# A change to a kernel

A Trainium2 kernel in Tile. Each change is traced through the code before it is run; then its result is given, and at the end why.

## The inputs

From the reference program:

~~~python
D_MODEL = 1024
BATCH = 1
SEQ = 256
DEPTH = 2
CHUNK = 64
Q_BLOCK = 128
N_MIXERS = 2
EPS = 1e-6
MLA_HEADS = 16
MLA_NOPE = 64
MLA_ROPE = 32
MLA_V = 64
MLA_Q_LORA = 384
MLA_KV_LORA = 256
MLA_IN = MLA_Q_LORA + MLA_KV_LORA + MLA_ROPE
ROPE_THETA = 10000.0
SSM_EXPAND = 2
D_INNER = SSM_EXPAND * D_MODEL
SSM_HEADDIM = 64
SSM_HEADS = D_INNER // SSM_HEADDIM
SSM_GROUPS = 4
SSM_HPG = SSM_HEADS // SSM_GROUPS
SSM_STATE = 128
SSM_CONV = 4
SSM_CHUNK = CHUNK
CONV_DIM = D_INNER + 2 * SSM_GROUPS * SSM_STATE
SSM_IN = D_INNER + CONV_DIM + SSM_HEADS
D_FF = 2816
N_EXPERTS = 8
TOP_K = 2
D_EXPERT = 2816
kernel_name = "hybrid_mla_mamba2_moe_adaln_stream"
~~~

The reference program's inputs, by name, type and shape:

~~~text
x: float32 [1, 256, 1024]
c: float32 [1, 1024]
positions: int32 [1, 256]
ada_w: float32 [2, 1024, 6144]
ada_b: float32 [2, 6144]
norm_g: float32 [2, 2, 1024]
mla_w_in: float32 [1, 1024, 672]
mla_q_norm: float32 [1, 384]
mla_kv_norm: float32 [1, 256]
mla_w_uq: float32 [1, 384, 1536]
mla_w_ukv: float32 [1, 256, 2048]
mla_w_out: float32 [1, 1024, 1024]
ssm_w_in: float32 [1, 1024, 5152]
ssm_conv_w: float32 [1, 4, 3072]
ssm_conv_b: float32 [1, 3072]
ssm_dt_bias: float32 [1, 32]
ssm_a_log: float32 [1, 32]
ssm_d: float32 [1, 32]
ssm_norm: float32 [1, 2048]
ssm_w_out: float32 [1, 2048, 1024]
ffn_w_gate: float32 [1, 1024, 2816]
ffn_w_up: float32 [1, 1024, 2816]
ffn_w_down: float32 [1, 2816, 1024]
moe_w_router: float32 [1, 1024, 8]
moe_w_gate: float32 [1, 8, 1024, 2816]
moe_w_up: float32 [1, 8, 1024, 2816]
moe_w_down: float32 [1, 8, 2816, 1024]
final_norm: float32 [1024]
~~~

## The kernel

This version passes the check below. Parts that the changes do not touch are left out, as marked.

~~~python
import math
from contextlib import ExitStack
import numpy as np
import concourse.bass as bass
import concourse.tile as tile
from concourse import mybir
from concourse.bass import ds
from concourse._compat import with_exitstack
F32 = mybir.dt.float32
F32R = mybir.dt.float32r
I32 = mybir.dt.int32
U32 = mybir.dt.uint32
AF = mybir.ActivationFunctionType
ALU = mybir.AluOpType
AX = mybir.AxisListType
PSUM = bass.MemoryType.PSUM
P = 128
S = 256
D = 1024
DC = D // P
EPS = 1e-6
NH, NOPE, ROPE, VD = 16, 64, 32, 64
QL, KVL = 384, 256
DFF = 2816
DI = 2048
SH, SHD, SG, SN = 32, 64, 4, 128
HPG = SH // SG
NE = 8
ATT_SCALE = (NOPE + ROPE) ** -0.5
NEG = -1.0e30
MAGIC = 12582912.0
C_ID, C_FREQ, C_V, C_U, C_IOTA, C_ROT = 0, 128, 129, 257, 385, 514
NCONST = 642
NMORE = 2
# ... lines 35 to 47 left out
def rows(ap, n, off=0):
    return bass.AP(tensor=ap.tensor, offset=ap.offset + off, ap=[[P, n], [1, P]])
def bcast(ap, n, off=0, parts=P):
    return bass.AP(tensor=ap.tensor, offset=ap.offset + off, ap=[[0, parts], [1, n]])
@with_exitstack
def body(ctx: ExitStack, tc, x, c, positions, ada_w, ada_b, norm_g,
# ... lines 54 to 58 left out
    V, A, PE, G, SP = nc.vector, nc.scalar, nc.tensor, nc.gpsimd, nc.sync
    per = ctx.enter_context(tc.tile_pool(name="per", bufs=1, side="left"))
    rawp = ctx.enter_context(tc.tile_pool(name="rawp", bufs=8, side="left"))
    hlp = ctx.enter_context(tc.tile_pool(name="hlp", bufs=4, side="left"))
    xctx = ctx.enter_context(ExitStack())
    px = xctx.enter_context(tc.tile_pool(name="px", bufs=1, side="right"))
    dctx = ctx.enter_context(ExitStack())
    pd = dctx.enter_context(tc.tile_pool(name="pd", bufs=1, side="right"))
    nrm = dctx.enter_context(tc.tile_pool(name="nrm", bufs=2, side="right"))
    def scoped(ectx, name, bufs=1, side="right"):
        return ectx.enter_context(tc.tile_pool(name=name, bufs=bufs, side=side, reuse_waits="tile"))
    banks = {}
    def psum(ectx, **tags):
        pool = ectx.enter_context(tc.tile_pool(name="ps" + "_".join(tags), bufs=1, space=PSUM, reuse_waits="tile"))
        banks.clear()
        banks.update({t: (pool, t, n) for t, n in tags.items()})
    def pt(tag):
        pool, tag, n = banks[tag]
        return pool.tile([P, 512], F32, tag=tag, name=tag, bufs=n)
    extra, turn, halved = [], [0], []
    def raw(n):
        pool = rawp
        if extra:
            pool = rawp if turn[0] < 8 else extra[0]
            turn[0] = (turn[0] + 1) % (8 + NMORE)
        t = pool.tile([P, 2048], F32, tag="raw", name="raw")
        return t[:, :n]
    def load(ap, k):
        n = ap.shape[1]
        t = raw(k * n).rearrange("p (k n) -> p k n", k=k)
        SP.dma_start(t, ap.rearrange("(k p) n -> p k n", p=P))
        return t
    def load8(ap):
        return [load(ap[h * 512:(h + 1) * 512, :], 4) for h in range(2)]
    def hilo(n):
        hi = hlp.tile([P, 1024], F32R, tag="whi", name="whi")
        lo = hlp.tile([P, 1024], F32R, tag="wlo", name="wlo")
        return hi[:, :n], lo[:, :n]
    def packed(src):
        k, h, n = src.shape[1:]
        t = hlp.tile([P, 1024], F32, tag="whi", name="wcp")[:, :k * h * n]
        A.copy(t.rearrange("p (k h n) -> p k h n", k=k, h=h), src)
        return t.rearrange("p (k m) -> p k m", k=k)
    def split(hi, lo, src):
        return A.copy(hi, src), V.tensor_sub(lo, src, hi)
    def parts(w):
        k, n = w.shape[1], w.shape[2]
        step = min(k, 1024 // n)
        res = []
        for k0 in range(0, k, step):
            m = min(step, k - k0)
            hi, lo = hilo(m * n)
            hi = hi.rearrange("p (k n) -> p k n", k=m)
            lo = lo.rearrange("p (k n) -> p k n", k=m)
            halved[:] = split(hi, lo, w[:, k0:k0 + m, :])
            res += [(hi[:, i, :], lo[:, i, :]) for i in range(m)]
        return res
    def unit8(w, c0, n):
        return parts(w[0][:, :, c0:c0 + n]) + parts(w[1][:, :, c0:c0 + n])
    def cols(ws, sl):
        return [(hi[:, sl], lo[:, sl]) for hi, lo in ws]
    pctx = ctx.enter_context(ExitStack())
    psum(pctx, mm=5, n=2, m=1)
    cT = pd.tile([P, DC], F32, name="cT")
    SP.dma_start(cT, c.rearrange("o (k p) -> p (o k)", p=P))
    cond = pd.tile([P, DC], F32, name="cond")
    A.activation(cond, cT, AF.Silu)
    ones = per.tile([P, P], F32, name="ones")
    g2row = per.tile([P, D], F32, name="g2row")
    V.memset(ones, 1.0)
    eps_t = per.tile([P, 1], F32, name="eps_t")
    V.memset(eps_t, EPS)
    few = per.tile([P, 3], F32, name="few")
    warm, halfpi, zero = few[:, 0:1], few[:, 1:2], few[:, 2:3]
    V.memset(zero, 0.0)
    ej = per.tile([P, 2, S + 2 * NE], F32R, name="ej")
    uones = per.tile([P, 2, P], F32R, name="uones")
    V.memset(halfpi, math.pi / 2)
    cst = per.tile([P, NCONST], F32, name="cst")
    ident = cst[:, C_ID:C_ID + P]
    vecs = pd.tile([P, 3, P], F32, name="vecs")
    vecT = pd.tile([P, 3, P], F32, name="vecT")
    mod = pd.tile([P, 2, 48], F32, name="mod")
    def vec_block(b, n):
        ps = pt("n")
        PE.transpose(ps[:, :n], vecs[:n, b, :], ident[:n, :n])
        V.tensor_copy(vecT[:, b, :n], ps[:, :n])
    def ada_load(i, u):
        return load8(ada_w[i, :, u * 512:(u + 1) * 512])
    def ada_sum(w, acc):
        A.activation(acc, w[0][:, 0, :], AF.Copy, scale=cond[:, 0:1])
        for k in range(1, DC):
            V.scalar_tensor_tensor(acc, w[k // 4][:, k % 4, :], cond[:, k:k + 1], acc, op0=ALU.mult, op1=ALU.add)
    def ada_unit(i, u):
        acc = nrm.tile([P, 512], F32, tag="acc", name="acc")
        ada_sum(ada_load(i, u), acc)
        ps = pt("m")
        if i == 0 and u < 10:
            for m in range(4):
                PE.matmul(ps[:, m:m + 1], acc[:, m * P:(m + 1) * P], ones[:, 0:1], start=m == 0, stop=True,
                          skip_group_check=True)
            V.tensor_add(mod[:, i, 4 * u:4 * u + 4], ps[:, 0:4], vecT[:, 0, 48 * i + 4 * u:48 * i + 4 * u + 4])
        else:
            for m in range(4):
                PE.transpose(ps[:, m * P:(m + 1) * P], acc[:, m * P:(m + 1) * P], ident)
            dst = mod[:, i, 4 * u:4 * u + 4]
            for m in range(4):
                A.activation(acc[:, m * P:(m + 1) * P], ps[:, m * P:(m + 1) * P], AF.Copy,
                             accum_out=dst[:, m:m + 1])
            V.tensor_add(dst, dst, vecT[:, 0, 48 * i + 4 * u:48 * i + 4 * u + 4])
    def ada_sums(w):
        both = hlp.tile([P, 1024], F32, tag="wlo", name="acc2")
        acc = [both[:, z * 512:(z + 1) * 512] for z in range(2)]
        for k, wk in enumerate(t[:, k, :] for t in w for k in range(t.shape[1])):
            a = acc[k % 2]
            if k == 0:
                A.activation(a, wk, AF.Copy, scale=cond[:, k:k + 1])
            elif k == 1:
                V.tensor_scalar(a, wk, cond[:, k:k + 1], None, op0=ALU.mult)
            else:
                V.scalar_tensor_tensor(a, wk, cond[:, k:k + 1], a, op0=ALU.mult, op1=ALU.add)
        return acc
    def ada_pair(u, sums, warm=(0, 0)):
        ps = pt("m")
        for i, acc in enumerate(sums):
            keep_warm(warm[i])
            for z in range(2):
                for m in range(4):
                    c = 4 * i + m
                    PE.matmul(ps[:, c:c + 1], acc[z][:, m * P:(m + 1) * P], ones[:, 0:1],
                              start=z == 0 and c == 0, stop=z == 1, skip_group_check=True)
        four = lambda t: t.rearrange("p (i c) -> p i c", c=8)[:, :, 4 * u:4 * u + 4]
        V.tensor_add(four(mod[:, 0, 0:16]), ps[:, 0:8].rearrange("p (i c) -> p i c", c=4), four(vecT[:, 0, 0:16]))
    def keep_warm(n, bank="mm"):
        ps = pt(bank) if n else None
        for _ in range(n):
            PE.matmul(ps[:, :P], ones, ones, start=True, stop=True)
    gsc = pd.tile([P, 2, 2, DC], F32, name="gsc")
    def make_gsc(i, t, k0=0, k1=DC):
        sc = mod[:, i, 24 * t + 8 + k0:24 * t + 8 + k1]
        g = vecT[:, 0, 96 + 16 * i + 8 * t + k0:96 + 16 * i + 8 * t + k1]
        V.scalar_tensor_tensor(gsc[:, i, t, k0:k1], sc, 1.0, g, op0=ALU.add, op1=ALU.mult)
    def squares(src, nch, warmed):
        acc = nrm.tile([P, S], F32, tag="ss", name="ss")
        A.activation(acc, src(0), AF.Square)
        sqs = [acc]
        for k in range(1, nch):
            sq = nrm.tile([P, S], F32, tag="sq", name="sq")
            A.activation(sq, src(k), AF.Square)
            if k == warmed:
                A.activation(warm, sq[:, 0:1], AF.Sqrt)
            if k < nch - (4 if nch == 8 else 2):
                V.tensor_add(acc, acc, sq)
            else:
                sqs.append(sq)
        return sqs
    def rstd_cols(ps, src, nch, scale, newton=False, warmed=None):
        sqs = squares(src, nch, warmed)
        for i, sq in enumerate(sqs):
            for j in range(2):
                PE.matmul(ps[:, S + j:S + j + 1], sq[:, j * P:(j + 1) * P], ones[:, 0:1],
                          start=(i == 0 and j == 0), stop=(i == len(sqs) - 1), skip_group_check=True)
        rt = nrm.tile([P, 6], F32, tag="r", name="r")
        r, ms, t = rt[:, 0:2], rt[:, 2:4], rt[:, 4:6]
        if newton:
            V.tensor_scalar(ms, ps[:, S:S + 2], scale, EPS, op0=ALU.mult, op1=ALU.add)
            V.tensor_scalar(t.bitcast(I32), ms.bitcast(I32), 1, None, op0=ALU.arith_shift_right)
            V.tensor_scalar(r.bitcast(I32), t.bitcast(I32), -1.0, float(0x5f3759df), op0=ALU.mult, op1=ALU.add)
            for _ in range(3):
                V.tensor_mul(t, r, r)
                V.scalar_tensor_tensor(t, t, -0.5, ms, op0=ALU.mult, op1=ALU.mult)
                V.scalar_tensor_tensor(r, t, 1.5, r, op0=ALU.add, op1=ALU.mult)
        else:
            A.activation(r, ps[:, S:S + 2], AF.Sqrt, bias=eps_t, scale=scale)
            V.reciprocal(r, r)
        return r
    def rstd_of(src, nch, scale, newton=False, warmed=None):
        ps = pt("n")
        return spread(ps, rstd_cols(ps, src, nch, scale, newton, warmed))
    def spread(ps, r):
        for j in range(2):
            PE.matmul(ps[:, j * P:(j + 1) * P], r[:, j:j + 1].to_broadcast([P, P]), ident, start=True, stop=True)
        return ps[:, :S]
    def x_rstd():
        return rstd_of(lambda k: xT[:, k, :], DC, 1.0 / D, warmed=1)
    def normmod(i, t, r=None, ks=range(DC), whole=None):
        r = x_rstd() if r is None else r
        for k in ks:
            g, sh = gsc[:, i, t, k:k + 1], mod[:, i, 24 * t + k:24 * t + k + 1]
            tt = nrm.tile([P, S], F32, tag="tt", name="tt")
            V.scalar_tensor_tensor(tt, xT[:, k, :], g, r, op0=ALU.mult, op1=ALU.mult)
            if whole is not None:
                A.activation(whole[:, k, :], tt, AF.Identity, bias=sh)
                continue
            a = A.activation(hT_hi[:, k, :], tt, AF.Identity, bias=sh)
            v = V.scalar_tensor_tensor(hT_lo[:, k, :], tt, sh, hT_hi[:, k, :], op0=ALU.add, op1=ALU.subtract)
        return None if whole is not None else (a, v)
    def behind(ectx, insts):
        for i in insts:
            ectx.enter_context(tc.issue_after(i.ins))
    def mm3(ps, pairs, first=True, last=True, skip=False):
        n = len(pairs)
        for i, ((whi, wlo), (ahi, alo)) in enumerate(pairs):
            PE.matmul(ps, whi, ahi, start=(first and i == 0), stop=False, skip_group_check=skip)
            PE.matmul(ps, whi, alo, start=False, stop=False, skip_group_check=skip)
            PE.matmul(ps, wlo, ahi, start=False, stop=(last and i == n - 1), skip_group_check=skip)
    def kouter(regions, act):
        n = len(act)
        for k in range(n):
            for ps, first, ws, sl in regions:
                mm3(ps, [((ws[k][0][:, sl], ws[k][1][:, sl]), act[k])], first=first and k == 0,
                    last=k == n - 1, skip=True)
    def halves(ps, ws):
        return [(ps[:, t * S:(t + 1) * S], t == 0, ws, slice(t * 128, (t + 1) * 128)) for t in range(2)]
    def resid(ps, k, i, t):
        V.scalar_tensor_tensor(xT[:, k, :], ps, mod[:, i, 24 * t + 16 + k:24 * t + 17 + k], xT[:, k, :],
                               op0=ALU.mult, op1=ALU.add)
    xT = px.tile([P, DC, S], F32, name="xT")
    wrt = pd.tile([P, DC, NE], F32, name="wrt")
    wrg = pd.tile([P, DC, NE], F32, name="wrg")
    lg0 = pd.tile([P, NE], F32, name="lg0")
    lg = pd.tile([P, 2, NE], F32, name="lg")
    rtok = pd.tile([P, 2], F32, name="rtok")
    with ExitStack() as lctx:
        mp = scoped(lctx, "mla")
        mctx = lctx.enter_context(ExitStack())
        mi = scoped(mctx, "mlap")
        hctx = lctx.enter_context(ExitStack())
        mh = scoped(hctx, "mlah")
        h32 = mh.tile([P, DC, S], F32, name="h32")
        def win_load(k0, n):
            return load(mla_w_in[0, k0 * P:(k0 + n) * P, :], n)
# ... lines 291 to 303 left out
        pos_i = mi.tile([P, S], I32, tag="t2", name="pos_i", bufs=2)
# ... lines 305 to 307 left out
        r = nrm.tile([P, 2], F32, tag="r", name="r")
        for j in range(2):
            A.activation(h32[:, 4 * j:4 * j + 4, :].rearrange("p k s -> p (k s)"), x_in[:, j, :], AF.Square,
                         accum_out=r[:, j:j + 1])
        A.activation(r, r, AF.Sqrt, bias=eps_t, scale=1.0 / D)
        V.reciprocal(r, r)
        for q in range(4):
# ... lines 315 to 324 left out
        normmod(0, 0, r, range(4), whole=h32)
# ... lines 326 to 330 left out
        def win_mm(k, regions):
            for ps, first, sl in regions:
                PE.matmul(ps, win[k // 3][:, k % 3, sl], h32[:, k, :], start=first and k == 0, stop=k == DC - 1,
                          skip_group_check=True)
# ... lines 335 to 339 left out
        normmod(0, 0, r, range(4, 8), whole=h32)
        ct = mp.tile([P, S], F32, name="ct")
        st = mp.tile([P, S], F32, name="st")
        ang = mi.tile([P, S], F32, tag="t1", name="ang", bufs=2)
        kk = mi.tile([P, S], F32, tag="tr", name="kk", bufs=2)
# ... lines 345 to 347 left out
        V.tensor_scalar(kk, kk, MAGIC, None, op0=ALU.add)
        V.tensor_scalar(kk, kk, MAGIC, None, op0=ALU.subtract)
# ... lines 350 to 359 left out
        A.activation(ct, kk, AF.Sin, bias=halfpi, scale=-1.0)
        qT = mp.tile([98, NH, S], F32, name="qT")
        kT = mp.tile([98, NH, S], F32, name="kT")
# ... lines 363 to 371 left out
        pr = mh.tile([P, 5, S], F32, name="pr")
        def latent(k0, n, g0):
            r = rstd_of(lambda k: pr[:, k0 + k, :], n, 1.0 / (n * P), warmed=1)
            lat = mi.tile([P, n, S], F32, name=f"lat{k0}")
            for k in range(n):
                V.scalar_tensor_tensor(lat[:, k, :], pr[:, k0 + k, :], vecT[:, 2, g0 + k:g0 + k + 1], r,
                                       op0=ALU.mult, op1=ALU.mult)
            return lat
        def rope(src, n):
            tr = mi.tile([P, S], F32, tag="tr", name="tr", bufs=2)[:n]
            t1 = mi.tile([P, S], F32, tag="t1", name="t1", bufs=2)[:n]
            t2 = mi.tile([P, S], F32, tag="t2", name="t2", bufs=2)[:n]
            A.copy(tr, src)
            ps = pt("mm")
            PE.matmul(ps[:n, :S], cst[:n, C_ROT:C_ROT + n], tr, start=True, stop=True)
            V.tensor_mul(t1, tr, ct[:n, :])
            V.tensor_mul(t2, ps[:n, :S], st[:n, :])
            return t1, t2
        def mm32(ps, lhs, rhs, n):
            for k in range(n):
                PE.matmul(ps, lhs(k), rhs(k), start=(k == 0), stop=(k == n - 1))
# ... lines 393 to 406 left out
        v_sb = mp.tile([P, 2, NH * VD], F32, name="v_sb")
# ... lines 408 to 421 left out
        pctx.close()
        psum(lctx, sc=2, tp=2, o=1, mm=2, m=1)
        mw = scoped(lctx, "mlaw", 2)
        aT_hi = mw.tile([P, DC, S], F32R, name="aT_hi", bufs=1)
        aT_lo = mw.tile([P, DC, S], F32R, name="aT_lo", bufs=1)
        at = [(aT_hi[:, k, :], aT_lo[:, k, :]) for k in range(DC)]
        wo = []
        def queries(b):
            w = load(mla_w_uq[0, :, b * 384:(b + 1) * 384], 3).rearrange("p k (h n) -> p k h n", h=4)
            wn, wr = packed(w[:, :, :, 0:64]), packed(w[:, :, :, 64:96])
            for t in range(2):
                ps = pt("mm")
                mm32(ps[:, :S], lambda k: wn[:, k, t * P:(t + 1) * P], lambda k: cq[:, k, :], 3)
                for q in range(2):
                    A.activation(qT[0:64, 4 * b + 2 * t + q, :], ps[64 * q:64 * q + 64, :S], AF.Copy, scale=ATT_SCALE)
            ps = pt("mm")
            mm32(ps[:, :S], lambda k: wr[:, k, :], lambda k: cq[:, k, :], 3)
            t1, t2 = rope(ps[:, :S], P)
            V.tensor_add(t1, t1, t2)
            for q in range(4):
                A.activation(qT[64:96, 4 * b + q, :], t1[32 * q:32 * q + 32, :], AF.Copy, scale=ATT_SCALE)
        def attend(hp):
            ops = pt("o")
            for h2 in range(2):
                h = 2 * hp + h2
                sc = pt("sc")
                PE.matmul(sc[:, 0:128], qT[:, h, 0:128], kT[:, h, 0:128], start=True, stop=True)
                PE.matmul(sc[:, 128:384], qT[:, h, 128:256], kT[:, h, :], start=True, stop=True)
                mx = mw.tile([P, 2], F32, tag="mx", name="mx")
                V.reduce_max(mx[:, 0:1], sc[:, 0:128], axis=AX.X, negate=True)
                V.reduce_max(mx[:, 1:2], sc[:, 128:384], axis=AX.X, negate=True)
                pe = mw.tile([P, 384], F32, tag="pe", name="pe", bufs=3)
                sm = mw.tile([P, 2], F32, tag="sm", name="sm")
                A.activation(pe[:, 0:128], sc[:, 0:128], AF.Exp, bias=mx[:, 0:1],
                             accum_out=sm[:, 0:1])
                A.activation(pe[:, 128:384], sc[:, 128:384], AF.Exp, bias=mx[:, 1:2],
                             accum_out=sm[:, 1:2])
                V.reciprocal(sm, sm)
                V.tensor_scalar(pe[:, 0:128], pe[:, 0:128], sm[:, 0:1], None, op0=ALU.mult)
                V.tensor_scalar(pe[:, 128:384], pe[:, 128:384], sm[:, 1:2], None, op0=ALU.mult)
                tp = pt("tp")
                for i in range(3):
                    PE.transpose(tp[:, i * P:(i + 1) * P], pe[:, i * P:(i + 1) * P], ident)
                pT = mw.tile([P, 384], F32, tag="pT", name="pT", bufs=3)
                A.copy(pT, tp[:, :384])
                r0 = h2 * 64
                vs = slice(h * 64, h * 64 + 64)
                PE.matmul(ops[r0:r0 + 64, 0:128], v_sb[:, 0, vs], pT[:, 0:128], start=True, stop=True)
                PE.matmul(ops[r0:r0 + 64, 128:256], v_sb[:, 0, vs], pT[:, 128:256], start=True, stop=False)
                PE.matmul(ops[r0:r0 + 64, 128:256], v_sb[:, 1, vs], pT[:, 256:384], start=False, stop=True)
            split(aT_hi[:, hp, :], aT_lo[:, hp, :], ops[:, :S])
        for b in range(4):
            queries(b)
            attend(2 * b)
            attend(2 * b + 1)
            ada_unit(0, 4 + b)
        for half in range(2):
            w = load8(mla_w_out[0, :, half * 512:(half + 1) * 512])
            for m in range(2):
                ps = pt("mm")
                ws = unit8(w, m * 256, 256)
                for t in range(2):
                    mm3(ps[:, t * S:(t + 1) * S], list(zip(cols(ws, slice(t * P, (t + 1) * P)), at)))
                for t in range(2):
                    resid(ps[:, t * S:(t + 1) * S], 4 * half + 2 * m + t, 0, 0)
            ada_unit(0, 8 + half)
        make_gsc(0, 1)
    ph = scoped(dctx, "ph")
    hT_hi = ph.tile([P, DC, S], F32R, name="hT_hi")
    hT_lo = ph.tile([P, DC, S], F32R, name="hT_lo")
    act = [(hT_hi[:, k, :], hT_lo[:, k, :]) for k in range(DC)]
    with ExitStack() as lctx:
        fw = scoped(lctx, "ffn", 2)
        psum(lctx, y=4, gu=3, m=1)
        banks["n"] = banks["m"]
        normed = normmod(0, 1)
        yps = [pt("y") for _ in range(4)]
        nsl = (DFF + 511) // 512
        def ffn_gu(s):
            n = min(512, DFF - 512 * s)
            wg = load8(ffn_w_gate[0, :, s * 512:s * 512 + n])
            wu = load8(ffn_w_up[0, :, s * 512:s * 512 + n])
            ahi = fw.tile([P, 4, S], F32R, tag="ahi", name="ahi")
            alo = fw.tile([P, 4, S], F32R, tag="alo", name="alo")
            for u in range(n // 256):
                pg, pu = pt("gu"), pt("gu")
                wgs = unit8(wg, u * 256, 256)
                if s == 0 and u == 0:
                    wus = unit8(wu, u * 256, 256)
                    kouter(halves(pg, wgs) + halves(pu, wus), act)
                    behind(lctx, normed)
                else:
                    kouter(halves(pg, wgs), act)
                    wus = unit8(wu, u * 256, 256)
                    kouter(halves(pu, wus), act)
                sg = fw.tile([P, 512], F32, tag="sg", name="sg")
                A.activation(sg, pg, AF.Silu)
                V.tensor_mul(sg, sg, pu)
                a2 = sg.rearrange("p (t s) -> p t s", t=2)
                split(ahi[:, 2 * u:2 * u + 2, :], alo[:, 2 * u:2 * u + 2, :], a2)
            return ahi, alo, n // P
        def ffn_down(s, ahi, alo, nch):
            last = s == nsl - 1
            for u in range(nch // 2):
                r0 = s * 512 + u * 256
                ws = parts(load(ffn_w_down[0, r0:r0 + 256, :], 2))
                for m in range(DC):
                    sl = slice(m * 128, (m + 1) * 128)
                    for k in range(2):
                        kk = 2 * u + k
                        mm3(yps[m // 2][:, (m % 2) * S:(m % 2 + 1) * S],
                            [((ws[k][0][:, sl], ws[k][1][:, sl]), (ahi[:, kk, :], alo[:, kk, :]))],
                            first=(s == 0 and kk == 0 and m % 2 == 0),
                            last=(last and kk == nch - 1), skip=True)
        SP.dma_start(g2row, bcast(ada_b, D, off=2 * 6 * D - D))
        todo = [(0, 10), (0, 11)] + [(1, u) for u in range(10)]
        prev = None
        for s in range(nsl):
# ... lines 540 to 543 left out
            for i, u in todo[2 * s:2 * s + 2]:
                ada_unit(i, u)
        ffn_down(nsl - 1, *prev)
        make_gsc(1, 0)
        for k in range(DC):
            resid(yps[k // 2][:, (k % 2) * S:(k % 2 + 1) * S], k, 0, 1)
    sctx = ctx.enter_context(ExitStack())
    early = []
    with ExitStack() as lctx:
        sp1 = scoped(lctx, "ssm1")
        sc_ = scoped(lctx, "ssmc", 2)
        sw = scoped(lctx, "ssmw", 2)
        psum(sctx, y=4, s=2, **{"in": 2})
        banks["n"] = banks["m"] = banks["s"]
        SP.dma_start(vecs[0:96, 1, :], rows(ssm_conv_w, 96))
        SP.dma_start(vecs[96:120, 1, :], rows(ssm_conv_b, 24))
        hrow = sp1.tile([P, 2, SH], F32, name="hrow")
        SP.dma_start(hrow[:, 0, :], bcast(ssm_dt_bias, SH))
        SP.dma_start(hrow[:, 1, :], bcast(ssm_a_log, SH))
        d_bc = sp1.tile([P, SH], F32, name="d_bc")
        SP.dma_start(d_bc, bcast(ssm_d, SH))
        vec_block(1, 120)
        dcol = sp1.tile([P, 16], F32, name="dcol")
# ... lines 567 to 569 left out
        pick = sp1.tile([SH, SH], F32R, name="pick")
# ... lines 571 to 573 left out
        SP.dma_start(wrt, moe_w_router[0].rearrange("(k p) n -> p k n", p=P))
        V.tensor_copy(ej, zero.unsqueeze(2).to_broadcast([P, 2, S + 2 * NE]))
        for j in range(2):
            V.tensor_copy(ej[:, j, j * P:(j + 1) * P], ident)
        V.tensor_copy(uones[:, 0, :], umask)
        V.tensor_copy(uones[:, 1, :], ones)
        normed = normmod(1, 0)
        wr = load(ssm_w_in[0, :, 5120:5152], DC)
        wb = load8(ssm_w_in[0, :, 4096:4608])
        wdt = parts(wr)
        wb0 = unit8(wb, 0, 256)
        ps, psb0 = pt("in"), pt("y")
        kouter(halves(psb0, wb0) + [(ps[:32, :S], True, wdt, slice(0, 32))], act)
        behind(lctx, normed)
        xr = nrm.tile([P, S], F32, tag="tt", name="xr")[:SH]
# ... lines 589 to 592 left out
        dt = sp1.tile([P, 2, SH], F32, name="dt")
        da = sp1.tile([P, 2, SH], F32, name="da")
        four = nrm.tile([P, 4, 2, SH], F32, tag="sq", name="four", bufs=2)
# ... lines 596 to 600 left out
        A.activation(e, e, AF.Exp, scale=-1.0)
        A.activation(hrow[:, 1, :], hrow[:, 1, :], AF.Exp)
        V.tensor_scalar(z, e, 2.0, None, op0=ALU.add)
# ... lines 604 to 609 left out
        V.scalar_tensor_tensor(q, q, 1.0, z, op0=ALU.add, op1=ALU.mult)
        V.tensor_scalar(xb, xb, 0.0, None, op0=ALU.max)
        V.scalar_tensor_tensor(dt, q, 2.0, xb, op0=ALU.mult, op1=ALU.add)
        V.scalar_tensor_tensor(da, dt, -1.0, hrow[:, 1, :].unsqueeze(1).to_broadcast([P, 2, SH]),
                               op0=ALU.mult, op1=ALU.mult)
        cum_hi = sp1.tile([SH, S], F32R, name="cum_hi")
        cum_lo = sp1.tile([SH, S], F32R, name="cum_lo")
        pcum = sp1.tile([P, 2, SH], F32, name="pcum")
        cum = nrm.tile([P, S], F32, tag="tt", name="cum")[:SH]
# ... lines 619 to 643 left out
        def ssm_exp(g, m0, m1):
            for j, m in enumerate((m0, m1)):
                A.activation(m, m, AF.Exp, scale=1.0 if g == 0 else -1.0)
        def ssm_decay(g, m0, m1):
            V.tensor_mul(m0, m0, cb0[:, g, :].unsqueeze(1).to_broadcast([P, HPG, S]))
            V.tensor_mul(m1, m1, cb1[:, g, :].unsqueeze(1).to_broadcast([P, HPG, P]))
        def decay_tiles():
            return (sw.tile([P, HPG, S], F32, tag="m0", name="m0"), sw.tile([P, HPG, P], F32, tag="m1", name="m1"))
# ... lines 652 to 654 left out
        def unit(w, u, evac, ps=None, bank="in"):
            if ps is None:
                ws = unit8(w, u * 256, 256)
                ps = pt(bank)
                kouter(halves(ps, ws), act)
            for t in range(2):
                evac(2 * u + t, ps[:, t * S:(t + 1) * S])
        def conv(dst, ps, ch):
            cw = lambda j: vecT[:, 1, 24 * j + ch:24 * j + ch + 1]
            t = sc_.tile([P, S], F32, tag="cv", name="cv")
            A.activation(t, ps, AF.Identity, bias=vecT[:, 1, 96 + ch:97 + ch], scale=cw(3))
            for j in range(1, 4):
                V.scalar_tensor_tensor(t[:, j:], ps[:, :S - j], cw(3 - j), t[:, j:],
                                       op0=ALU.mult, op1=ALU.add)
            A.activation(dst, t, AF.Silu)
        bT = sw.tile([P, SG, S], F32, tag="zg", name="bT", bufs=3)
        cmT = sw.tile([P, SG, S], F32, tag="zg", name="cmT", bufs=3)
# ... lines 672 to 677 left out
        def ssm_xdt(g, xg):
            xdt = sw.tile([P, 2, 512], F32, tag="xdt", name="xdt", bufs=1)
            for j in range(2):
                ps = pt("s")
                for t in range(4):
                    PE.transpose(ps[:, t * P:(t + 1) * P], xg[:, t, j * P:(j + 1) * P], ident)
                V.tensor_tensor(xdt[:, j, :].rearrange("p (h d) -> p h d", h=HPG),
                                ps.rearrange("p (h d) -> p h d", h=HPG),
                                dt[:, j, HPG * g:HPG * g + HPG].unsqueeze(2).to_broadcast([P, HPG, SHD]),
                                ALU.mult)
            return xdt
        yps = [pt("y") for _ in range(4)]
        def ssm_y(g, xg, zg, xdt, m0, m1):
            for t2 in range(2):
                ps = pt("s")
                for h4 in range(4):
                    h = 4 * t2 + h4
                    o = ps[64 * (h % 2):64 * (h % 2) + 64, (h4 // 2) * S:(h4 // 2 + 1) * S]
                    hs = slice(h * 64, h * 64 + 64)
                    PE.matmul(o, xdt[:, 0, hs], m0[:, h, :], start=True, stop=False, skip_group_check=True)
                    PE.matmul(o[:, 128:256], xdt[:, 1, hs], m1[:, h, :], start=False, stop=True,
                              skip_group_check=True)
                for i in range(2):
                    t = 2 * t2 + i
                    V.scalar_tensor_tensor(xg[:, t, :], xg[:, t, :], dcol[:, 4 * g + t:4 * g + t + 1],
                                           ps[:, i * S:(i + 1) * S], op0=ALU.mult, op1=ALU.add)
                    V.tensor_mul(xg[:, t, :], xg[:, t, :], zg[:, t, :])
        def ssm_norm_of(g, xg, zg):
            r = rstd_of(lambda k: xg[:, k, :], 4, 1.0 / 512, newton=True)
            yhi = sw.tile([P, 4, S], F32R, tag="zg", name="yhi", bufs=3)
            ylo = sw.tile([P, 4, S], F32R, tag="xg", name="ylo", bufs=3)
            for t in range(4):
                gn = vecT[:, 2, 5 + 4 * g + t:6 + 4 * g + t]
                V.scalar_tensor_tensor(xg[:, t, :], xg[:, t, :], gn, r, op0=ALU.mult, op1=ALU.mult)
                split(yhi[:, t, :], ylo[:, t, :], xg[:, t, :])
            return yhi, ylo
        def ssm_out(g, u, yhi, ylo, then=None):
            r0 = g * 512 + u * 256
            ws = parts(load(ssm_w_out[0, r0:r0 + 256, :], 2))
            for m in range(DC):
                if then is not None:
                    then(m)
                sl = slice(m * 128, (m + 1) * 128)
                for k in range(2):
                    kk = 2 * u + k
                    mm3(yps[m // 2][:, (m % 2) * S:(m % 2 + 1) * S],
                        [((ws[k][0][:, sl], ws[k][1][:, sl]), (yhi[:, kk, :], ylo[:, kk, :]))],
                        first=(g == 0 and kk == 0 and m % 2 == 0),
                        last=(g == SG - 1 and kk == 3), skip=True)
        def last_gate(u):
            acc = nrm.tile([P, 512], F32, tag="acc", name="acc")
            ada_sum(ada_load(1, u), acc)
            sl = slice((u - 10) * 512, (u - 9) * 512)
            ps = pt("m")
            PE.matmul(ps, ones, acc, start=True, stop=True)
            V.tensor_add(g2row[:, sl], ps, g2row[:, sl])
        def state(g, st):
            ssm_y(g, st["xg"], st["zg"], st["xdt"], *st["m"])
            return ssm_norm_of(g, st["xg"], st["zg"])
        cb0 = sp1.tile([P, SG, S], F32, name="cb0")
        cb1 = sp1.tile([P, SG, P], F32, name="cb1")
        def ssm_cb():
            for g in range(SG):
                ps = pt("y")
                PE.matmul(ps[:, 0:256], bT[:, g, 0:128], cmT[:, g, :], start=True, stop=True)
                PE.matmul(ps[:, 256:384], bT[:, g, 128:256], cmT[:, g, 128:256], start=True, stop=True)
                V.tensor_mul(cb0[:, g, 0:128], ps[:, 0:128], umask)
                A.copy(cb0[:, g, 128:256], ps[:, 128:256])
                V.tensor_mul(cb1[:, g, :], ps[:, 256:384], umask)
        y = st = None
        for g in range(SG):
            more = g < SG - 1
            xg = sw.tile([P, 4, S], F32, tag="xg", name="xg", bufs=3)
            zg = sw.tile([P, 4, S], F32, tag="zg", name="zg", bufs=3)
            cx = lambda t, ps: conv(xg[:, t, :], ps, 4 * g + t)
            cz = lambda t, ps: A.activation(zg[:, t, :], ps, AF.Silu)
            wx = load8(ssm_w_in[0, :, 2048 + 512 * g:2560 + 512 * g])
            unit(wx, 0, cx)
            if g:
                y = state(g - 1, st)
            m2 = decay_tiles() if more else None
            steps = (lambda q: ssm_steps(g + 1, q, *m2)) if more else (lambda q: None)
            steps(0)
            unit(wx, 1, cx)
# ... lines 762 to 767 left out
            steps(2)
            if g and more:
                ssm_out(g - 1, 0, *y)
            unit(wz, 1, cz)
            steps(3)
            xdt = ssm_xdt(g, xg)
            if g and more:
                ssm_out(g - 1, 1, *y)
            if more:
# ... lines 777 to 785 left out
        y = y2
        make_gsc(1, 1)
        ssm_out(SG - 1, 0, *y)
        A.activation(warm, zg[:, 3, 0:1], AF.Sqrt, scale=0.0)
        V.tensor_mul(wrg, wrt, gsc[:, 1, 1, :].unsqueeze(2).to_broadcast([P, DC, NE]))
        ps_lg = pt("in")
        for k in range(DC):
            PE.matmul(ps_lg[:, 2 * NE:3 * NE], mod[:, 1, 24 + k:25 + k].to_broadcast([P, P]), wrt[:, k, :],
                      start=(k == 0), stop=(k == DC - 1), skip_group_check=True)
        V.tensor_copy(lg0, ps_lg[:, 2 * NE:3 * NE])
        pst = {}
        ssq = sp1.tile([P, 2, 2], F32, name="ssq")
        junk = sw.tile([P, 512], F32, tag="m1", name="junk")
        def finish(k0):
            for k in (k0, k0 + 1):
                resid(yps[k // 2][:, (k % 2) * S:(k % 2 + 1) * S], k, 1, 0)
        def logits(k0):
            for k in (k0, k0 + 1):
                for j in range(2):
                    PE.matmul(ps_lg[:, j * NE:(j + 1) * NE], xT[:, k, j * P:(j + 1) * P], wrg[:, k, :],
                              start=False, stop=(k == DC - 1), skip_group_check=True)
        def token_rows(k0):
            q = k0 // 4
            for j in range(2):
                if k0 % 4 == 0:
                    pst[q, j] = pt(("in", "s", "s", "y")[2 * q + j])
                for k in (k0, k0 + 1):
                    PE.transpose(pst[q, j][:, k % 4 * P:(k % 4 + 1) * P], xT[:, k, j * P:(j + 1) * P], ident)
                if k0 % 4 == 2:
                    A.activation(junk, pst[q, j], AF.Square, accum_out=ssq[:, q, j:j + 1])
        def then(m):
            if m == 0:
                early.append(parts(load(moe_w_gate[0, 0, 0:256, 0:1024], 2)))
            if m in (4, 6):
                finish(m - 4)
            if m in (5, 7):
                logits(m - 5)
            if m == 7:
                token_rows(0)
# ... lines 825 to 832 left out
        V.tensor_add(rtok, ssq[:, 0, :], ssq[:, 1, :])
        A.activation(rtok, rtok, AF.Sqrt, bias=eps_t, scale=1.0 / D)
        V.reciprocal(rtok, rtok)
        for j in range(2):
            V.scalar_tensor_tensor(lg[:, j, :], ps_lg[:, j * NE:(j + 1) * NE], rtok[:, j:j + 1], lg0,
                                   op0=ALU.mult, op1=ALU.add)
    extra.append(scoped(ctx, "rawm", NMORE, "left"))
    ep = scoped(ctx, "moe", 1, "left")
    x_tok = ep.tile([P, 2, D], F32, name="x_tok")
    xt_hi = ep.tile([P, 2, D], F32R, name="xt_hi")
    xt_lo = ep.tile([P, 2, D], F32R, name="xt_lo")
    top = ep.tile([P, 2, 8], F32, name="top")
    tix = ep.tile([P, 2, 8], U32, name="tix")
    wts = ep.tile([P, 2, 4], F32, name="wts")
    m12 = ep.tile([P, 2, 2, NE], F32, name="m12")
    sel = ep.tile([P, 2, NE], F32R, name="sel")
    gates = ep.tile([P, 2, NE], F32, name="gates")
    pos = ep.tile([P, 2, NE], F32, name="pos")
# ... lines 851 to 853 left out
    for j in range(2):
        V.max_index(tix[:, j, :], top[:, j, :], lg[:, j, :])
    V.tensor_tensor(m12, iota8.unsqueeze(1).unsqueeze(1).to_broadcast([P, 2, 2, NE]),
                    tix[:, :, 0:2].unsqueeze(3).to_broadcast([P, 2, 2, NE]), ALU.is_equal)
    V.tensor_add(sel, m12[:, :, 0, :], m12[:, :, 1, :])
    ps = pt("y")
# ... lines 860 to 864 left out
    gain = ep.tile([P, DC], F32, name="gain")
    shift = ep.tile([P, DC], F32, name="shift")
    V.tensor_copy(gain, gsc[:, 1, 1, :])
    V.tensor_copy(shift, mod[:, 1, 24:32])
    for (q, j), ps in pst.items():
        sl = slice(q * 512, (q + 1) * 512)
        held = A.activation(xt_hi[:, j, sl], ps, AF.Copy, scale=rtok[:, j:j + 1])
        V.scalar_tensor_tensor(xt_lo[:, j, sl], ps, rtok[:, j:j + 1], xt_hi[:, j, sl],
                               op0=ALU.mult, op1=ALU.subtract)
    fn_row = ep.tile([P, D], F32, name="fn_row")
# ... lines 875 to 877 left out
    def slots(dst, posc):
        for j in range(2):
            last = V.tensor_scalar(dst[:, j, :], iota, posc(j), None, op0=ALU.is_equal)
        return last
    def select(e):
        psel = ew.tile([P, 2, 2, P], F32R, tag="psel", name="psel")
        for i in range(2):
            last = slots(psel[:, :, i, :], lambda j: pos[:, j, e + i:e + i + 1])
        return psel, last
# ... lines 887 to 889 left out
    for (q, j), ps in pst.items():
# ... lines 891 to 901 left out
    cmx = ep.tile([P, 1], F32, name="cmx")
    cnt_i = ep.tile([P, 1], I32, name="cnt_i")
    ps = pt("y")
# ... lines 905 to 911 left out
        def __init__(self):
            self.now, self.due = 0, {}
        def at(self, t, fn, rank=0):
            self.due.setdefault(t, []).append((rank, fn))
        def tick(self):
            for _, fn in sorted(self.due.pop(self.now, []), key=lambda w: w[0]):
                fn()
            self.now += 1
        def job(self, t, fn, wait=2):
            def start():
                empty = fn()
                self.at(self.now + wait, empty)
            self.at(t, start, 1)
    ticks = Ticks()
    def gathered():
        return (ew.tile([P, DC, P], F32R, tag="xe_hi", name="xe_hi", bufs=3),
                ew.tile([P, DC, P], F32R, tag="xe_lo", name="xe_lo", bufs=3))
    def gather(xs, sel2, cc, bank="t", first=False):
        m = len(xs) * P
        ps = pt(bank)
# ... lines 932 to 934 left out
        def empty():
            g, sh = gain[:, cc:cc + 1], shift[:, cc:cc + 1]
            tt = ew.tile([P, 2 * P], F32, tag="gt", name="gt")
            if first:
                V.tensor_scalar(tt[:, :m], ps[:, :m], g, sh, op0=ALU.mult, op1=ALU.add)
            else:
                A.activation(tt[:, :m], ps[:, :m], AF.Identity, bias=sh, scale=g)
            for i, (hi, lo) in enumerate(xs):
                split(hi[:, cc, :], lo[:, cc, :], tt[:, i * P:(i + 1) * P])
        return empty
    SL = ((0, 1024), (1024, 1024), (2048, 768))
    class Expert:
        def __init__(self, wg, wu, wd, pe, gcol, xhi, xlo):
            self.wg, self.wu, self.wd, self.pe, self.gcol = wg, wu, wd, pe, gcol
            self.xhi, self.xlo = xhi, xlo
            self.acc, self.at = {}, [{}, {}, {}]
        def prep(self, dt=F32R):
            ps = pt("t")
            n = S + 2 * NE
            for j in range(2):
                PE.matmul(ps[:, :n], self.pe[:, j, :], ej[:, j, :], start=(j == 0), stop=(j == 1))
            def empty():
                self.pT = ew.tile([P, S], dt, tag="peT", name="peT")
                A.copy(self.pT, ps[:, :S])
                self.gs = ew.tile([P, 1], F32, tag="gs", name="gs")
                self.gcol(self.gs, ps[:, S:S + 2 * NE].rearrange("p (z e) -> p z e", z=2))
            return empty
        def stream(self, which, s):
            w = self.wg if which == "g" else self.wu
            c0, n = SL[s]
            acc = [pt("a") for _ in range(2)]
            self.acc[which, s] = acc
            for u in range(4):
                ws = early.pop() if early else parts(load(w[u * 256:u * 256 + 256, c0:c0 + n], 2))
                for k in range(2):
                    kk = 2 * u + k
                    self.acc3(acc, n, self.xhi[:, kk, :], self.xlo[:, kk, :], *ws[k],
                              kk == 0, kk == DC - 1)
                ticks.tick()
        @staticmethod
        def acc3(banks, n, ahi, alo, whi, wlo, first, last, skip=False):
            for a, w, f, l in ((ahi, whi, first, False), (ahi, wlo, False, False), (alo, whi, False, last)):
                for b in range((n + 511) // 512):
                    m = min(512, n - 512 * b)
                    res = PE.matmul(banks[b][:, :m], a, w[:, b * 512:b * 512 + m], start=f, stop=l,
                                    skip_group_check=skip)
            return res
        def silu(self, s):
            n = SL[s][1]
            self.sg = ew.tile([P, 1024], F32, tag="sg", name="sg")
            for b, bank in enumerate(self.acc["g", s]):
                m = min(512, n - 512 * b)
                A.activation(self.sg[:, b * 512:b * 512 + m], bank[:, :m], AF.Silu)
        def mul(self, s):
            n = SL[s][1]
            for b, bank in enumerate(self.acc["u", s]):
                m = min(512, n - 512 * b)
                sl = slice(b * 512, b * 512 + m)
                V.tensor_mul(self.sg[:, sl], self.sg[:, sl], bank[:, :m])
        def tr(self, s, q):
            m = min(4, SL[s][1] // P - 4 * q)
            ps = pt("t")
            for i in range(m):
                PE.transpose(ps[:, i * P:(i + 1) * P], self.sg[:, (4 * q + i) * P:(4 * q + i + 1) * P], ident)
            def empty():
                hi = ew.tile([P, 4, P], F32R, tag="at_hi", name="at_hi")
                lo = ew.tile([P, 4, P], F32R, tag="at_lo", name="at_lo")
                split(hi[:, :m, :], lo[:, :m, :], ps[:, :m * P].rearrange("p (k n) -> p k n", k=m))
                self.at[s].update({4 * q + i: (hi[:, i, :], lo[:, i, :]) for i in range(m)})
            return empty
        def down(self, s):
            c0, n = SL[s]
            if s == 0:
                self.y = [pt("y") for _ in range(2)]
            for q in range(0, n // P, 2):
                ws = parts(load(self.wd[c0 + q * P:c0 + (q + 2) * P, :], 2))
                for k in range(2):
                    kk = q + k
                    self.acc3(self.y, D, *self.at[s][kk], *ws[k],
                              c0 + kk == 0, c0 // P + kk == DFF // P - 1, True)
                ticks.tick()
        def down_part(self, c0, n, k0, m):
            r0 = SL[2][0] + k0 * P
            ws = parts(load(self.wd[r0:r0 + m * P, c0:c0 + n], m))
            for k in range(m):
                res = self.acc3([self.y[c0 // 512][:, c0 % 512:]], n, *self.at[2][k0 + k], *ws[k],
                                False, r0 // P + k == DFF // P - 1, True)
            return res
        def weigh(self, cuts=((0, 512), (512, 512)), whole=False):
            self.yg = ew.tile([P, D], F32, tag="sg", name="yg")
            if not whole:
                self.yhi = ew.tile([P, D], F32R, tag="yhi", name="yhi", bufs=1)
                self.ylo = ew.tile([P, D], F32R, tag="ylo", name="ylo", bufs=1)
            for c0, n in cuts:
                sl = slice(c0, c0 + n)
                V.scalar_tensor_tensor(self.yg[:, sl], self.y[c0 // 512][:, c0 % 512:c0 % 512 + n], self.gs,
                                       g2row[:, sl], op0=ALU.mult, op1=ALU.mult)
                if not whole:
                    split(self.yhi[:, sl], self.ylo[:, sl], self.yg[:, sl])
        def scatter(self, j, c0, n=512, whole=False, bank="t"):
            sl, sj = slice(c0, c0 + n), slice(j * P, (j + 1) * P)
            ps = pt(bank)
            if whole:
                PE.matmul(ps[:, :n], self.pT[:, sj], self.yg[:, sl], start=True, stop=True)
            else:
                PE.matmul(ps[:, :n], self.pT[:, sj], self.yhi[:, sl], start=True, stop=False)
                PE.matmul(ps[:, :n], self.pT[:, sj], self.ylo[:, sl], start=False, stop=True)
            return lambda: V.tensor_add(x_tok[:, j, sl], ps[:, :n], x_tok[:, j, sl])
        def finish(self):
            self.prep()()
            self.weigh()
            for j, c0 in JC:
                self.scatter(j, c0)()
    JC = [(j, c0) for j in range(2) for c0 in (0, 512)]
# ... lines 1049 to 1053 left out
    def prepare(e):
        nxt["psel"], _ = select(e)
        nxt["xs"] = gathered(), gathered()
# ... lines 1057 to 1098 left out
    sums = ep.tile([P, 2, 3], F32, name="sums")
    rout = ep.tile([P, 2], F32, name="rout")
    def squared(j, i):
        c0, n = cuts[i]
        A.activation(x_sq[:, c0:c0 + n], x_tok[:, j, c0:c0 + n], AF.Square, accum_out=sums[:, j, i:i + 1])
    def root(j):
        r = rout[:, j:j + 1]
        V.reduce_sum(r, sums[:, j, :], axis=AX.X)
        A.activation(r, r, AF.Sqrt, bias=eps_t, scale=1.0 / D)
        V.reciprocal(r, r)
    def put(j, nh, gained):
        sl = slice(nh * 512, (nh + 1) * 512)
        if gained:
            A.activation(ot[j][:, sl], ot[j][:, sl], AF.Copy, scale=rout[:, j:j + 1])
        else:
            V.scalar_tensor_tensor(ot[j][:, sl], x_tok[:, j, sl], rout[:, j:j + 1], fn_row[:, sl],
                                   op0=ALU.mult, op1=ALU.mult)
        SP.dma_start(out[0, j * P:(j + 1) * P, sl], ot[j][:, sl])
    def norm_tiles():
        return (ew.tile([P, D], F32, tag="xe_hi", name="x_sq", bufs=3),
                [ew.tile([P, D], F32, tag="xe_hi", name="ot", bufs=3) for _ in range(2)])
# ... lines 1120 to 1140 left out
    with tc.If(count > P):
        pos2 = ep.tile([P, 2, NE], F32, name="pos2")
        V.tensor_scalar(pos2, pos, float(P), None, op0=ALU.subtract)
        ecur = ep.tile([P, 1], F32, name="ecur")
        V.memset(ecur, 0.0)
        with tc.For_i(0, NE, 1) as ei:
            pick = ew.tile([P, NE], F32, tag="pick", name="pick")
            pcur = ew.tile([P, 2, NE + 1], F32, tag="pcur", name="pcur")
            V.tensor_scalar(pick, iota8, ecur, None, op0=ALU.is_equal)
            psel = ew.tile([P, 2, 2, P], F32R, tag="psel", name="psel")
# ... lines 1151 to 1157 left out
            def gcol(dst, src):
                gm = ew.tile([P, 2, NE], F32, tag="gm", name="gm")
                V.tensor_mul(gm, src, pick.unsqueeze(1).to_broadcast([P, 2, NE]))
                V.reduce_sum(dst, gm, axis=AX.XY)
# ... lines 1162 to 1182 left out
_INS = ["x", "c", "positions", "ada_w", "ada_b", "norm_g",
# ... lines 1184 to 1187 left out
def kernel(**inputs):
# ... lines 1189 to 1193 left out
    for name, a in given:
        arrays[f"in_{name}_dram"] = a
        args.append(nc.dram_tensor(f"in_{name}_dram", a.shape, mybir.dt.from_np(a.dtype),
                                   kind="ExternalInput").ap())
    args.append(nc.dram_tensor("out_0_dram", (1, S, D), F32, kind="ExternalOutput").ap())
# ... lines 1199 to 1203 left out
~~~

## The check

Each version is built for the chip and then run in the instruction-level simulator with its race detector on. The run must end, and the outputs must be finite and agree with the reference within bounds. A version can fail by a data race, a semaphore race, a deadlock, NaN or inf, wrong values, a read of memory that it has not written, or a refusal by the build. The simulator fills memory that was never written with NaN and refuses most reads of bytes that still belong to an earlier tile. Tile gives a tile its slot at its first write; tiles of one tag take their slots in the order in which the code first writes them, while other ready work may be reordered; a deadlock over slots is found when the kernel is built.

## Change 1, to the kernel above

~~~diff
--- before.py
+++ after.py
@@ -253,6 +253,14 @@
             a = A.activation(hT_hi[:, k, :], tt, AF.Identity, bias=sh)
             v = V.scalar_tensor_tensor(hT_lo[:, k, :], tt, sh, hT_hi[:, k, :], op0=ALU.add, op1=ALU.subtract)
         return None if whole is not None else (a, v)
+    def unnormed(hi, lo, i, t):
+        for k in range(DC):
+            g = gsc[:, i, t, k:k + 1]
+            A.activation(hi[:, k, :S], xT[:, k, :], AF.Copy, scale=g)
+            V.scalar_tensor_tensor(lo[:, k, :S], xT[:, k, :], g, hi[:, k, :S], op0=ALU.mult, op1=ALU.subtract)
+        sl = slice(S, S + 1)
+        split(hi[:, :, sl], lo[:, :, sl], mod[:, i, 24 * t:24 * t + 8].unsqueeze(2))
+        return [(hi[:, k, :], lo[:, k, :]) for k in range(DC)]
     def behind(ectx, insts):
         for i in insts:
             ectx.enter_context(tc.issue_after(i.ins))
@@ -475,6 +483,9 @@
             attend(2 * b)
             attend(2 * b + 1)
             ada_unit(0, 4 + b)
+        for u in (8, 9):
+            ada_unit(0, u)
+        make_gsc(0, 1)
         for half in range(2):
             w = load8(mla_w_out[0, :, half * 512:(half + 1) * 512])
             for m in range(2):
@@ -484,8 +495,6 @@
                     mm3(ps[:, t * S:(t + 1) * S], list(zip(cols(ws, slice(t * P, (t + 1) * P)), at)))
                 for t in range(2):
                     resid(ps[:, t * S:(t + 1) * S], 4 * half + 2 * m + t, 0, 0)
-            ada_unit(0, 8 + half)
-        make_gsc(0, 1)
     ph = scoped(dctx, "ph")
     hT_hi = ph.tile([P, DC, S], F32R, name="hT_hi")
     hT_lo = ph.tile([P, DC, S], F32R, name="hT_lo")
@@ -494,9 +503,28 @@
         fw = scoped(lctx, "ffn", 2)
         psum(lctx, y=4, gu=3, m=1)
         banks["n"] = banks["m"]
-        normed = normmod(0, 1)
-        yps = [pt("y") for _ in range(4)]
+        first = unnormed(*[fw.tile([P, DC, S + 1], F32R, name="uT", bufs=1) for _ in range(2)], 0, 1)
+        yps = []
         nsl = (DFF + 511) // 512
+        def first_unit(sg, wgs, wus):
+            ps = [pt("y") for _ in range(4)]
+            kouter([(ps[i][:, :S + 1], True, (wgs, wus)[i // 2], slice(i % 2 * P, (i % 2 + 1) * P)) for i in range(4)],
+                   first)
+            r = x_rstd()
+            rs = fw.tile([P, S], F32, name="rs", bufs=1)
+            A.copy(rs, r)
+            normed = normmod(0, 1, r)
+            behind(lctx, normed)
+            bias = fw.tile([P, 4], F32, name="bias", bufs=1)
+            tmp = fw.tile([P, 4, S], F32, name="tmp", bufs=1)
+            for i in range(4):
+                V.tensor_copy(bias[:, i:i + 1], ps[i][:, S:S + 1])
+                V.tensor_mul(tmp[:, i, :], ps[i][:, :S], rs)
+                sl = slice(i % 2 * S, (i % 2 + 1) * S)
+                if i < 2:
+                    A.activation(sg[:, sl], tmp[:, i, :], AF.Silu, bias=bias[:, i:i + 1])
+                else:
+                    V.scalar_tensor_tensor(sg[:, sl], tmp[:, i, :], bias[:, i:i + 1], sg[:, sl], op0=ALU.add, op1=ALU.mult)
         def ffn_gu(s):
             n = min(512, DFF - 512 * s)
             wg = load8(ffn_w_gate[0, :, s * 512:s * 512 + n])
@@ -504,24 +532,25 @@
             ahi = fw.tile([P, 4, S], F32R, tag="ahi", name="ahi")
             alo = fw.tile([P, 4, S], F32R, tag="alo", name="alo")
             for u in range(n // 256):
-                pg, pu = pt("gu"), pt("gu")
                 wgs = unit8(wg, u * 256, 256)
+                sg = fw.tile([P, 512], F32, tag="sg", name="sg")
                 if s == 0 and u == 0:
                     wus = unit8(wu, u * 256, 256)
-                    kouter(halves(pg, wgs) + halves(pu, wus), act)
-                    behind(lctx, normed)
+                    first_unit(sg, wgs, wus)
                 else:
+                    pg, pu = pt("gu"), pt("gu")
                     kouter(halves(pg, wgs), act)
                     wus = unit8(wu, u * 256, 256)
                     kouter(halves(pu, wus), act)
-                sg = fw.tile([P, 512], F32, tag="sg", name="sg")
-                A.activation(sg, pg, AF.Silu)
-                V.tensor_mul(sg, sg, pu)
+                    A.activation(sg, pg, AF.Silu)
+                    V.tensor_mul(sg, sg, pu)
                 a2 = sg.rearrange("p (t s) -> p t s", t=2)
                 split(ahi[:, 2 * u:2 * u + 2, :], alo[:, 2 * u:2 * u + 2, :], a2)
             return ahi, alo, n // P
         def ffn_down(s, ahi, alo, nch):
             last = s == nsl - 1
+            if s == 0:
+                yps.extend(pt("y") for _ in range(4))
             for u in range(nch // 2):
                 r0 = s * 512 + u * 256
                 ws = parts(load(ffn_w_down[0, r0:r0 + 256, :], 2))
~~~

### Trace

1. The diff, hunk by hunk.
 - `unnormed(hi, lo, i, t)`: per k, an ACT copy `xT*g` into `hi[:, k, :S]` and a DVE residue into `lo[:, k, :S]`. Column S of both gets the shift by `split`. It returns eight [P, 257] pairs.
 - MLA tail: `ada_unit(0, 8)`, `ada_unit(0, 9)` and `make_gsc(0, 1)` move ahead of the output projection; banks "m", tag "acc".
 - FFN head: `normmod(0, 1)` is replaced by two `uT` tiles from `fw`, [P, 8, 257] F32R, and `yps` starts empty. `first_unit` is new: four "y" banks, tiles `rs`, `bias`, `tmp`, and the norm.
 - `ffn_gu`: `sg` is allocated before the branch, and "gu" banks are taken only in the else branch.
 - `ffn_down`: `yps` is filled at s == 0.

2. Moved modulation units: is everything they need ready, and does anything read it too early? For i = 0, t = 1, `make_gsc` reads `mod[:, 0, 32:40]`. Unit u writes columns 4u..4u+3, so u = 8, 9 write 32..39. The shift `mod[:, 0, 24:32]` comes from u = 6, 7, issued at b = 2, 3 of the loop `ada_unit(0, 4 + b)`. The projection's `resid(..., 0, 0)` reads columns 16..23, from u = 4, 5. All sources precede their readers in the code, so Tile orders them. Each `ada_unit` takes one "m" bank and drops it after its add. Nothing is lost by the move.

3. Is the algebra of the first unit right? The old value is W^T(x·g·r + sh). With columns 0..255 holding x·g and column 256 holding sh, the product gives W^T(x·g) and W^T sh. r depends only on the token, so `V.tensor_mul(tmp[:, i, :], ps[i][:, :S], rs)` plus `bias` restores it. For i = 0, 1, `(wgs, wus)[0]` with slices 0:128 and 128:256 gives the gate, and `sl` is 0:256 and 256:512 of `sg`. For i = 2, 3, the up product meets the same halves of `sg`, already written by Silu. The arithmetic is sound.

4. PSUM for that unit. A region has 257 fp32, 1028 bytes, inside one 2048-byte bank. Four regions have four banks and each starts with `first` True at k = 0, so no `first_mm` clears another group's bits; the Trainium skill's PSUM page limits that clear to one bank. `x_rstd` takes bank "n", which is "m", and `normmod(0, 1, r)` reads r there. Each DVE instruction here has at most one PSUM tensor: `ps[i]` against `rs` in SBUF, so the copy `A.copy(rs, r)` removes the two-PSUM-input problem. The "y" banks of `first_unit` have their last readers before `ffn_down(0)`'s first write; none of those readers needs that write. No cycle arises there.

5. Weight slots. `unit8(w, c, 256)` makes two `parts` of k = 4, with step min(4, 1024 // 256) = 4, so two whi/wlo pairs per unit. `wgs` and `wus` together hold four of `hlp`'s four buffers, as the removed joint `kouter` also needed. `x_rstd` and `normmod` take nothing from `hlp`. This holds.

6. The two `uT` tiles: how many slots stand behind them? The line is `first = unnormed(*[fw.tile([P, DC, S + 1], F32R, name="uT", bufs=1) for _ in range(2)], 0, 1)`. Both calls have no `tag`, the same name, the same pool, and `bufs=1`. Such a tile without a tag here gets its tag from its name, so both fall under one tag with one slot. The naming elsewhere fits: `latent` makes two coexisting untagged tiles in the bufs=1 pool `mi` and names them apart, `name=f"lat{k0}"`; `aT_hi` and `aT_lo`, both bufs=1, have separate names too. Can the pair nevertheless share?

7. Follow the first writes. Trip k = 0: ACT writes `hi[:, 0, :S]`, so hi takes the only slot. Next, `V.scalar_tensor_tensor(lo[:, k, :S], ..., hi[:, k, :S], ...)` is lo's first write and needs a slot under the same tag. That slot is freed only after every accessor of hi, among them: ACT copies for k = 1..7, the `split` of column 256, the matmuls in `kouter(..., first)`, and this very DVE instruction, which reads `hi[:, 0, :S]`. So the instruction waits for a release that waits for itself.

8. Could reordering break the cycle? The self-dependency does not depend on any order: lo's first write must read hi, while hi's slot must be empty for lo. A second loop exists as well: `mm3` reads `alo` of k = 0 on PE before the last reads of `ahi` at k = 7. ACT can run ahead through k = 7 in `hi`, but lo stays without a slot. No schedule proceeds.

9. Remaining places. `hi[:, k, :]` has a row of 257 words, so odd k starts at 4 bytes past an 8-byte boundary, and the moving operand is an odd 257 F32R columns. The skill's SBUF page asks only for a multiple of the 4-byte element; whether F32R wants an even count, the Trainium skill does not say. This stays an open possibility of refusal, not a finding. `tmp`, `bias` and `rs` are allocated once and written before read. With `behind(lctx, normed)` the instructions after the norm on ACT and DVE queue behind the last norm instructions; those depend on xT, r, gsc and mod only, not on later work.

10. Space in `fw`: one uT slot is 8·257·4 = 8224 bytes, `tmp` 4096, `rs` 1024, `bias` 16, over 20 KiB already in the pool. Printed pools come to about 64 KiB raw, 32 KiB hlp, some 10 KiB per, and some 58 KiB on the right, well below 208 KiB with the growth. Space is not the limit.

11. Weighing: the algebra, banks and weight slots close. The single slot behind two simultaneously live `uT` tiles is certain on every schedule and is expected to stop the build's slot allocation as a deadlock. The odd F32R width is a lesser possibility, which could be met as a refusal. Forecast: deadlock found while the kernel is built.

Verdict before the run: it deadlocks (chance of passing: 5 in 100).

### Result

The version deadlocked.

~~~text
DeadlockException: Deadlock detected!
Tile uT_1420 (needed by I-1422, InstTensorScalarPtr from kernel.py::260) is waiting for a slot of tag 'uT' (without tag= or offset=, a tile's tag is its name) of pool 'ffn' (bufs=1); all of that tag's slots are held by uT_1419.
Tile whi_1653 (needed by I-1655, InstTensorCopy from kernel.py::103) is waiting for a slot of tag 'whi' (without tag= or offset=, a tile's tag is its name) of pool 'hlp' (bufs=4); all of that tag's slots are held by whi_1450, whi_1454, whi_1459, whi_1463.
Tile raw_2070 (needed by I-2071, InstDMACopy from kernel.py::89) is waiting for a slot of tag 'raw' (without tag= or offset=, a tile's tag is its name) of pool 'rawp' (bufs=8); all of that tag's slots are held by raw_1440, raw_1442, raw_1444, raw_1446, raw_1818, raw_1820, raw_1822, raw_1824.
If the tiles on a line above must be live at the same time, raise bufs= for their tag or give some of them another tag.
  line 1228, in kernel: with tile.TileContext(nc) as tc:
~~~

## Trying a fix

Steps 6 and 7 found it: `uT_1420` is `lo`, asked for at `kernel.py::260`, and `uT_1419` is `hi`, holding the one slot of tag `uT` in pool `ffn`. The `whi` and `raw` waits follow from it. The tag needs two slots; no other printed line repeats the slip.

~~~diff
--- before.py
+++ after.py
@@ -504,5 +504,5 @@
         psum(lctx, y=4, gu=3, m=1)
         banks["n"] = banks["m"]
-        first = unnormed(*[fw.tile([P, DC, S + 1], F32R, name="uT", bufs=1) for _ in range(2)], 0, 1)
+        first = unnormed(*[fw.tile([P, DC, S + 1], F32R, name="uT", bufs=2) for _ in range(2)], 0, 1)
         yps = []
         nsl = (DFF + 511) // 512
~~~

With two slots, `lo` can be written while `hi` is live, the first `kouter` can run, and its end releases the `whi` buffers and then the `raw` ones. The pool grows by 8224 bytes per partition, which fits. The main risk is the one step 9 left open: the F32R matmuls still stream an odd 257 columns, which the build had not yet judged, and a refusal there is about as likely as a pass. Chance of passing: 48 in 100.

The patched version was refused by the build.

~~~text
DOES NOT COMPILE: (Matmult: I-1471)Source Kernel "kernel:"File "kernel.py",line 270 [INTERNAL_ERROR] [NCC_IXCG864] ISA check failed
 6# 0x000055E7A2D6E59B in bin/walrus_driver
[cut]
~~~

### A second try, on top of the first

The first fault is gone: the build now allocates the slots and reaches code generation, where a fault that the deadlock hid shows. The message names Matmult I-1471 at `kernel.py` line 270, `ISA check failed`, and no field; its end is cut. Counted from `kernel.py::260`, the residue instruction in `unnormed`, line 270 is `PE.matmul(ps, whi, ahi, ...)` in `mm3`. What sets its new caller apart is the width: `S + 1` gives 257 F32R columns and a row of 1028 bytes, so odd k starts 4 bytes past an 8-byte boundary. Other printed calls of `mm3` stream 256. The odd count is the likely ground. A repair has to supply an even width in tile and region, with every column written; repeating the shift in column 257 does that and keeps column 256 for the bias.

~~~diff
--- before.py
+++ after.py
@@ -259,6 +259,6 @@
             A.activation(hi[:, k, :S], xT[:, k, :], AF.Copy, scale=g)
             V.scalar_tensor_tensor(lo[:, k, :S], xT[:, k, :], g, hi[:, k, :S], op0=ALU.mult, op1=ALU.subtract)
-        sl = slice(S, S + 1)
-        split(hi[:, :, sl], lo[:, :, sl], mod[:, i, 24 * t:24 * t + 8].unsqueeze(2))
+        sl = slice(S, S + 2)
+        split(hi[:, :, sl], lo[:, :, sl], mod[:, i, 24 * t:24 * t + 8].unsqueeze(2).to_broadcast([P, DC, 2]))
         return [(hi[:, k, :], lo[:, k, :]) for k in range(DC)]
     def behind(ectx, insts):
@@ -504,10 +504,10 @@
         psum(lctx, y=4, gu=3, m=1)
         banks["n"] = banks["m"]
-        first = unnormed(*[fw.tile([P, DC, S + 1], F32R, name="uT", bufs=2) for _ in range(2)], 0, 1)
+        first = unnormed(*[fw.tile([P, DC, S + 2], F32R, name="uT", bufs=2) for _ in range(2)], 0, 1)
         yps = []
         nsl = (DFF + 511) // 512
         def first_unit(sg, wgs, wus):
             ps = [pt("y") for _ in range(4)]
-            kouter([(ps[i][:, :S + 1], True, (wgs, wus)[i // 2], slice(i % 2 * P, (i % 2 + 1) * P)) for i in range(4)],
+            kouter([(ps[i][:, :S + 2], True, (wgs, wus)[i // 2], slice(i % 2 * P, (i % 2 + 1) * P)) for i in range(4)],
                    first)
             r = x_rstd()
~~~

The matmuls now stream 258 columns, and every k starts at a multiple of 8 bytes, so both oddities go. A region takes 1032 bytes of its 2048-byte bank, and the two tiles grow by 64 bytes together. The broadcast source of `split` is new, but `to_broadcast` operands are used elsewhere. The residual risks are that the check objected to something else, or a fault in the simulator run, which neither earlier build reached. Chance of passing: 86 in 100.

The patched version passed the check.

The run confirms both mends together: two slots behind `uT`, and 258 columns. The patched version was not run on a chip. The patch cures both faults and keeps the whole change; it costs 8288 bytes per partition beyond the one slot of change 1, and one duplicate column. The last try altered the column count and the row pitch at once, so the pass does not show which of them the ISA check refused. Separate names for the two tiles would have served as well as `bufs=2`.

## Why change 1 failed

A tile without `tag=` or `offset=` takes its name as its tag, as the deadlock message states, so such tiles of one name in one pool share the slots of one `bufs`. A tile whose first write reads another tile of the same tag needs a slot of its own. Before the change, `hT_hi` and `hT_lo` had separate names.

What can be said of the width comes from the runs: the build refused the F32R matmul with 257 moving columns and a row pitch of 257 words, and accepted it with 258 of both. An even width meets either reading.

On a chip. The build stops while the instructions are being ordered, so no program exists and nothing reaches a chip.

The trace in hindsight. The forecast was right about the first fault. Steps 6 and 7 decided it.

Step 2 does not name `vecT`, which the moved units and `make_gsc(0, 1)` also read; block 0 of it is filled in left-out lines. Step 10's "some 58 KiB on the right" can be recounted from the printed tiles: 8 KiB in `px`, about 4 in `pd`, about 10 in `nrm`, 16 in `ph` and 20 in `fw` before the growth; tiles in left-out lines could add to it.

Step 9's doubt about 257 F32R columns with odd rows was a real second fault, which the deadlock hid: the first try met it as a refusal, and step 11 had named that form. The algebra of step 3 stands within the check's bounds, since the patched version passed with the first unit in place.

To carry over. When a change allocates several tiles in a comprehension or helper with one fixed `name` and no `tag` or `offset`, count them as one tag and compare `bufs` with how many must be live together, above all where one tile's first write reads the other. When it appends one column to an F32R operand, check the width and the row pitch too.
